# A change to a kernel

A Trainium2 kernel in Tile. Each change is traced through the code before it is run; then its result is given, and at the end why.

## The inputs

From the reference program:

~~~python
D_MODEL = 1024
BATCH = 1
SEQ = 512
DEPTH = 2
GRID_W = 64
CTX_LEN = 256
HEAD_DIM = 64
NA_HEADS = 8
NA_WIN_ROWS = 8
NA_WIN_COLS = 16
GQA_Q_HEADS = 8
GQA_KV_HEADS = 2
Q_BLOCK = 128
ROPE_THETA = 10000.0
ROPE_AXIS_DIM = HEAD_DIM // 2
NA_DIM = NA_HEADS * HEAD_DIM
GQA_Q_DIM = GQA_Q_HEADS * HEAD_DIM
GQA_KV_DIM = GQA_KV_HEADS * HEAD_DIM
ATT_SPLITS = (NA_DIM, 2 * NA_DIM, 3 * NA_DIM, 3 * NA_DIM + GQA_Q_DIM, 3 * NA_DIM + GQA_Q_DIM + GQA_KV_DIM)
ATT_IN = 3 * NA_DIM + GQA_Q_DIM + 2 * GQA_KV_DIM
RWKV_HEADS = 8
RWKV_HEAD = 64
RWKV_DIM = RWKV_HEADS * RWKV_HEAD
DECAY_LORA = 32
ICLR_LORA = 32
GATE_LORA = 96
RWKV_GN_EPS = 64e-5
RWKV_IN = 4 * RWKV_DIM
MLSTM_HEADS = 4
MLSTM_HEAD = 128
MLSTM_DIM = MLSTM_HEADS * MLSTM_HEAD
MLSTM_CHUNK = 64
MLSTM_IN = 4 * MLSTM_DIM + 4 * MLSTM_HEADS
REC_IN = RWKV_IN + MLSTM_IN
D_MIX = NA_DIM + GQA_Q_DIM
N_EXPERTS = 64
TOP_K = 6
EXPERT_FF = 256
SHARED_FF = 256
ROUTED_SCALE = 2.5
MOE_BLOCK = 128
N_REC_LAYERS = DEPTH // 2
~~~

The reference program's inputs, by name, type and shape:

~~~text
x: float32 [1, 512, 1024]
c: float32 [1, 1024]
ctx: float32 [1, 256, 1024]
c_ctx: float32 [1024]
ada_w: float32 [2, 1024, 6144]
ada_b: float32 [2, 6144]
ln_g: float32 [2, 2, 1024]
ln_b: float32 [2, 2, 1024]
mix_w_out: float32 [2, 1024, 1024]
att_w_in: float32 [1, 1024, 2304]
na_rpb: float32 [1, 8, 15, 31]
qk_gain: float32 [1, 2, 64]
rec_w_in: float32 [1, 1024, 4112]
rwkv_mu: float32 [1, 6, 512]
rwkv_w0: float32 [1, 2, 512]
rwkv_w1: float32 [1, 2, 512, 32]
rwkv_w2: float32 [1, 2, 32, 512]
rwkv_a0: float32 [1, 2, 512]
rwkv_a1: float32 [1, 2, 512, 32]
rwkv_a2: float32 [1, 2, 32, 512]
rwkv_g1: float32 [1, 512, 96]
rwkv_g2: float32 [1, 96, 512]
rwkv_kvec: float32 [1, 2, 512]
rwkv_rk: float32 [1, 8, 64]
rwkv_gn: float32 [1, 2, 512]
mlstm_gate_b: float32 [1, 4, 4]
mlstm_norm: float32 [1, 512]
moe_router: float32 [2, 1024, 64]
moe_bias: float32 [2, 64]
moe_w1: float32 [2, 64, 1024, 256]
moe_w3: float32 [2, 64, 1024, 256]
moe_w2: float32 [2, 64, 256, 1024]
shared_w1: float32 [2, 1024, 256]
shared_w3: float32 [2, 1024, 256]
shared_w2: float32 [2, 256, 1024]
~~~

## The kernel

This version passes the check below. Parts that the changes do not touch are left out, as marked.

~~~python
import math
from contextlib import ExitStack
import numpy as np
import concourse.bass as bass
import concourse.tile as tile
from concourse import mybir
F32 = mybir.dt.float32
F32R = mybir.dt.float32r
BF16 = mybir.dt.bfloat16
I32 = mybir.dt.int32
AF = mybir.ActivationFunctionType
OP = mybir.AluOpType
AX = mybir.AxisListType
PSUM = bass.MemoryType.PSUM
DRAM = bass.MemoryType.DRAM
D = 1024
KT = 8
NLAT = 512
NCTX = 256
NTOK = NLAT + NCTX
# ... lines 21 to 36 left out
    slot = np.broadcast_to(1 + p[None, :], (128, 128)).astype(np.float32)
# ... lines 38 to 49 left out
    off, parts, at = {}, [], 0
# ... lines 51 to 94 left out
    off, parts, at = {}, [], 0
# ... lines 96 to 110 left out
        at = (0, 64, 32, 96)[n]
# ... lines 112 to 131 left out
def layouts(inp):
# ... lines 133 to 140 left out
    a["ada_b"] = np.ascontiguousarray(g["ada_b"].reshape(2, 48, 128).transpose(2, 0, 1))
# ... lines 142 to 145 left out
    blocks = [np.concatenate([w[:, p * 128:(p + 1) * 128], w[:, 512 + p * 128:512 + (p + 1) * 128]], 1)
              for p in range(4)]
    va, qb = w[:, 1024:1536], w[:, 1536:2048]
    blocks += [va[:, :256], va[:, 256:], qb[:, :256], qb[:, 256:], w[:, 2048:2304]]
    a["att_w"] = np.stack([kmajor(b) for b in blocks])
# ... lines 151 to 154 left out
    wo = g["mix_w_out"].copy()
# ... lines 156 to 159 left out
    a["ln_cols"] = np.ascontiguousarray(a["ln"].reshape(2, 2, 2, KT, 128).transpose(4, 0, 1, 2, 3))
# ... lines 161 to 174 left out
def weave(*parts):
    at = [[0, n, late[0] if late else 0.0, g] for g, n, *late in parts]
    while at:
        a = min(at, key=lambda a: a[2] + (1 - a[2]) * (a[0] + 0.5) / a[1])
        a[0] += 1
        if next(a[3], "end") == "end":
            at.remove(a)
class Kern:
    def __init__(self, tc, ins, out, es):
        self.tc, self.nc, self.i, self.out, self.es = tc, tc.nc, ins, out, es
        nc = self.nc
        self.cst = es.enter_context(tc.tile_pool(name="cst", bufs=1))
        self.ps = es.enter_context(tc.tile_pool(name="ps", bufs=1, space=PSUM))
        self.dr = es.enter_context(tc.tile_pool(name="dr", bufs=1, space=DRAM))
        self.flip = 0
        carr, off = constants()
        ct = self.cst.tile([128, carr.shape[1]], F32, name="consts")
# ... lines 192 to 197 stand in the diff
    def pair(self, shape=(128, 1024), dtype=F32):
        return self.ps.tile(list(shape), dtype, name="pp", tag="pp", bufs=2)
    def copy(self, out, in_):
        self.flip ^= 1
        if self.flip:
            self.nc.scalar.copy(out, in_)
        else:
            self.nc.vector.tensor_copy(out, in_)
    def split(self, hi, lo, src):
        self.nc.scalar.copy(hi, src)
        self.nc.vector.tensor_tensor(lo, src, hi.bitcast(F32), op=OP.subtract)
    def mm3(self, out, l_hi, l_lo, r_hi, r_lo, start, stop):
        mm = self.nc.tensor.matmul
# ... lines 211 to 228 stand in the diff
        nc.sync.dma_start(w, self.i["ada_w"][layer, n])
        p = self.bank((128, 256))
        for a in range(2):
            for g in range(4):
                nc.tensor.matmul(p[32 * g:32 * g + 32], self.c32[:, 4 * a + g, :], w[:, 4 * a + g, :],
                                 start=a == 0, stop=a == 1, tile_position=(0, 32 * g))
        m = pool.tile([128, 256], F32, name="modp", tag="modp", bufs=bufs)
        nc.scalar.copy(m, p)
        pc = self.bank((128, 2, 2))
        for q in range(2):
            nc.tensor.matmul(pc[:, q, :], m[:, q * 128:(q + 1) * 128], self.k_sel2, start=True, stop=True)
        out = self.mod[layer][:, 2 * n:2 * n + 2, :]
        nc.vector.tensor_tensor(out, pc, self.ada_b[:, layer, 2 * n:2 * n + 2, None].to_broadcast([128, 2, 2]),
# ... lines 242 to 244 left out
    def mod_cols(self, layer, which, stream):
        return self.mod[layer][:, which * KT:(which + 1) * KT, stream]
    def row(self, pool, cols, name, bufs=None):
        nc = self.nc
        out = pool.tile([128, D], F32, name=name, tag=name, bufs=bufs or 1)
        for h in range(2):
            p = self.bank()
            for q in range(4):
                nc.tensor.matmul(p[:, q * 128:(q + 1) * 128], cols[:, 4 * h + q:4 * h + q + 1].to_broadcast([128, 128]),
                                 self.k_ident, start=True, stop=True)
            nc.scalar.copy(out[:, h * 512:(h + 1) * 512], p)
        return out
    def attention(self, mT):
# ... lines 258 to 263 stand in the diff
        with tc.tile_pool(name="ada", bufs=1) as adp:
            mod = self.mod[0]
            for n in range(8):
                self.ada(0, n, adp, 4)
            for j in range(KT):
                xT = adp.tile([128, NTOK], F32, name="xT", tag="xT", bufs=4)
                nc.sync.dma_start(xT, i["x_cols"][:, j])
                for s, sl in ((0, slice(0, NLAT)), (1, slice(NLAT, NTOK))):
                    h = adp.tile([128, NLAT], F32, name="h", tag="h", bufs=3)[:, :sl.stop - sl.start]
                    nc.vector.tensor_scalar(h, xT[:, sl], mod[:, 8 + j, s:s + 1], mod[:, j, s:s + 1],
                                            op0=OP.mult, op1=OP.add)
                    self.split(h_hi[:, j, sl], h_lo[:, j, sl], h)
        wp = es.enter_context(tc.tile_pool(name="attw", bufs=1))
# ... lines 277 to 291 left out
        def project_T(wb, c, p):
            cs = slice(c * 128, (c + 1) * 128)
            for sl in (slice(0, NLAT), slice(NLAT, NTOK)):
                for k in range(KT):
                    self.mm3(p[:, sl], wb[0][:, k, cs], wb[1][:, k, cs], h_hi[:, k, sl], h_lo[:, k, sl],
                             k == 0, k == KT - 1)
        HI, LO = slice(0, 64), slice(64, 128)
        def stack_q(p, half):
            q = ap.tile([128, NTOK], F32R, name="qs", tag="qs", bufs=3)
            a, b = (HI, LO) if half == 0 else (LO, HI)
            nc.scalar.copy(q[a], p[a])
            nc.vector.tensor_tensor(q[b], p[a], q[a].bitcast(F32), op=OP.subtract)
            return q
        def stack_k(p, half, pool, bufs):
            k1 = pool.tile([128, NTOK], F32R, name="k1", tag="k1", bufs=bufs)
            k2 = pool.tile([128, NTOK], F32R, name="k2", tag="k2", bufs=bufs)
            a, b = (HI, LO) if half == 0 else (LO, HI)
            nc.scalar.copy(k1[a], p[a])
            nc.scalar.copy(k1[b], p[a])
# ... lines 311 to 318 left out
        def transposed(p, n):
            out = ap.tile([128, 6, 128], F32, name="pT", tag="pT", bufs=4)[:, :n]
            for c0 in range(0, n, 4):
                c1 = min(n, c0 + 4)
                t = self.bank((128, 4, 128))[:, :c1 - c0]
                for c in range(c0, c1):
                    nc.tensor.transpose(t[:, c - c0, :], p[:, c * 128:(c + 1) * 128], self.k_ident)
                self.copy(out[:, c0:c1], t)
            return out
        def pv(po, pTs, v, cols, sums, pr):
# ... lines 329 to 331 left out
            for c in range(n):
                for s in range(2):
                    nc.tensor.matmul(po[s * 64:s * 64 + 64], v[c][:, cols[s]:cols[s] + 64], pTs[s][:, c, :],
                                     start=c == 0, stop=c == n - 1, tile_position=(0, 64 * s))
            for s in range(2):
                nc.tensor.matmul(pr[s * 64:s * 64 + 64], rs[:, s:s + 1].to_broadcast([128, 64]), self.k_ident,
                                 start=True, stop=True, tile_position=(0, 64 * s))
        def close_block(po, pr, out):
            r = ap.tile([128, 512], F32, name="r", tag="r", bufs=2)[:, :po.shape[-1]]
            nc.scalar.copy(r, pr)
            nc.vector.tensor_tensor(out, po, r, op=OP.mult)
        def ctx_queries(Q, K, v, cols, out):
            po, pR = self.bank((128, 256)), self.bank((128, 256))
            for b in range(2):
                qs = slice(NLAT + b * 128, NLAT + (b + 1) * 128)
                pTs, sums = [], small(2, "sum")
                for s in range(2):
                    S = self.bank((128, 256))
# ... lines 350 to 353 left out
                    P = ap.tile([128, NTOK], F32, name="P", tag="P", bufs=3)
# ... lines 355 to 358 left out
        bp = tc.alloc_tile_pool(name="gqa", bufs=1)
# ... lines 360 to 372 left out
        for b in range(3):
            wb = weights((8, 6, 7)[b])
            for t in range(6):
# ... lines 376 to 378 left out
                sq = bp.tile([128, 4, 64], F32, name="sq", tag="sq", bufs=2)[:, :n]
# ... lines 380 to 413 left out
        for g in range(4):
# ... lines 415 to 419 left out
            for b in range(4):
                pTs, sums = [], small(2, "sum")
                qs = slice(b * 128, (b + 1) * 128)
                for s in range(2):
                    S = self.pair((128, NTOK))
# ... lines 425 to 429 left out
                    P = ap.tile([128, NTOK], F32, name="P", tag="P", bufs=3)
# ... lines 431 to 437 left out
        np_ = es.enter_context(tc.tile_pool(name="na", bufs=1))
# ... lines 439 to 455 left out
        for g in range(4):
# ... lines 457 to 469 left out
            for b in range(4):
                pTs, sums = [], small(2, "sum")
                qs = slice(b * 128, (b + 1) * 128)
                for s in range(2):
                    S = self.bank()
                    scores(S[:, 0:256], Q[s], qs, K[s], slice(key0[b], key0[b] + 256))
                    scores(S[:, 256:512], Q[s], qs, K[s], slice(NLAT, NTOK))
                    sl = np_.tile([128, 256], F32, name="sl", tag="sl", bufs=3)
# ... lines 478 to 484 left out
                    P = ap.tile([128, NTOK], F32, name="P", tag="P", bufs=3)
# ... lines 486 to 508 left out
    def layer_tail(self, layer, mT, x_in, finish):
# ... lines 510 to 513 left out
        with ExitStack() as es:
# ... lines 515 to 530 left out
            rk = mo.tile([128, nt, NE], F32, name="rk")
# ... lines 532 to 542 left out
            slot = mo.tile([128, 128], BF16, name="slot")
# ... lines 544 to 626 left out
            wp = es.enter_context(tc.tile_pool(name="experts", bufs=1))
# ... lines 628 to 631 left out
            G = 4
# ... lines 633 to 675 left out
            g2 = [self.row(wp, self.mod_cols(layer, 5, s), f"g2_{s}") for s in streams]
# ... lines 677 to 757 left out
            for t in range(nt):
                y = wp.tile([128, D], F32, name="xg", tag="xg", bufs=3)
                nc.sync.dma_start(y, self.acc[layer][t * 128:(t + 1) * 128])
                nc.vector.tensor_tensor(y, y, g2[st[t]], op=OP.mult)
# ... lines 762 to 768 left out
    def swiglu_out(self, pool, ph, w, gate):
# ... lines 770 to 778 left out
        for f in range(2):
            nc.tensor.transpose(pt[:, f], h[:, f * 128:(f + 1) * 128], self.k_ident)
        py = self.pair()
        if gate is None:
            hT = pool.tile([128, 2, 128], F32, name="hsT", tag="hsT", bufs=2)
            self.copy(hT, pt)
# ... lines 785 to 800 left out
    def scratch(self):
# ... lines 802 to 806 left out
        for n in range(2):
# ... lines 808 to 810 left out
            if n:
                nc.sync.dma_start(self.rows[n][NLAT:NTOK].rearrange("(a p) d -> p a d", p=128),
                                  z[:, None, :].to_broadcast([128, 2, D]))
            nc.sync.dma_start(self.acc[n].rearrange("(a p) d -> p a d", p=128),
                              z[:, None, :].to_broadcast([128, 7, D]))
        zp.release()
    def recurrent(self, x, new_mT):
        tc, nc, i = self.tc, self.nc, self.i
        with ExitStack() as es:
            bp = es.enter_context(tc.tile_pool(name="rec", bufs=1))
            carr, off = constants_rec()
            ct = bp.tile([128, carr.shape[1]], F32, name="consts_rec")
# ... lines 823 to 828 left out
            rc = bp.tile([128, 53], F32, name="rec_cols")
            nc.sync.dma_start(rc, i["rec_cols"])
            cols = rc[:, 0:52].rearrange("p (a j) -> p a j", j=4)
            self.c_mu, self.c_w0, self.c_a0 = cols[:, 0:6], cols[:, 6:8], cols[:, 8:10]
            self.c_kv, self.c_rk, self.c_gb = cols[:, 10:12], cols[:, 12], rc[:, 52:53]
            mu2 = bp.tile([128, 2, 6, 4], F32, name="mu2")
            nc.vector.tensor_scalar(mu2[:, 0], self.c_mu, 0.5, None, op0=OP.mult)
            nc.vector.tensor_scalar(mu2[:, 1], self.c_mu, -1.0, 1.0, op0=OP.mult, op1=OP.add)
            kv1 = bp.tile([128, 4], F32, name="kv1")
            nc.vector.tensor_scalar(kv1, self.c_kv[:, 1], -1.0, 1.0, op0=OP.mult, op1=OP.add)
# ... lines 839 to 845 stand in the diff
            nkv = bp.tile([128, 4], F32, name="nkv")
            nc.vector.tensor_scalar(nkv, self.c_kv[:, 0], -1.0, None, op0=OP.mult)
            with ExitStack() as es2:
                ml = es2.enter_context(tc.tile_pool(name="ml", bufs=1))
# ... lines 850 to 858 stand in the diff
    def rec_project(self, es, x, ml, R, mu2):
        tc, nc, i = self.tc, self.nc, self.i
        CT, LT = slice(0, NCTX), slice(NCTX, NTOK)
        hp = es.enter_context(tc.tile_pool(name="rhT", bufs=1))
        h_hi = hp.tile([128, KT, NTOK], F32R, name="h_hi")
        h_lo = hp.tile([128, KT, NTOK], F32R, name="h_lo")
        mod = self.mod[1]
        with tc.tile_pool(name="rh", bufs=1) as rh:
            for j in range(KT):
                d = slice(j * 128, (j + 1) * 128)
                for s, sl, ts in ((1, CT, (4, 5)), (0, LT, (0, 1, 2, 3))):
                    n = len(ts)
                    p = self.bank((128, 4, 128))[:, :n]
                    for q, t in enumerate(ts):
                        nc.tensor.transpose(p[:, q], x[:, t, d], self.k_ident)
                    h = rh.tile([128, NLAT], F32, name="h", tag="h", bufs=3)[:, :n * 128]
                    if s == 0:
                        src = p.rearrange("p b (c r) -> p b c r", r=8)
                        dst = h.rearrange("p (r b c) -> p b c r", b=4, c=16)
                        for b in range(4):
                            nc.vector.tensor_scalar(dst[:, b], src[:, b], mod[:, 8 + j, s:s + 1],
                                                    mod[:, j, s:s + 1], op0=OP.mult, op1=OP.add)
                    else:
                        nc.vector.tensor_scalar(h, p.rearrange("p a b -> p (a b)"), mod[:, 8 + j, s:s + 1],
                                                mod[:, j, s:s + 1], op0=OP.mult, op1=OP.add)
                    self.split(h_hi[:, j, sl], h_lo[:, j, sl], h)
        wp = es.enter_context(tc.tile_pool(name="rw", bufs=1))
        tp = es.enter_context(tc.tile_pool(name="rt", bufs=1))
        def project(b, out, segs=(CT, LT)):
# ... lines 888 to 892 left out
            for sl in segs:
                p = self.bank()[:, :sl.stop - sl.start]
                for k in range(KT):
                    self.mm3(p, hi[:, k], lo[:, k], h_hi[:, k, sl], h_lo[:, k, sl], k == 0, k == KT - 1)
                out(sl, p)
        def shifted(b, segs):
            pad = tp.tile([128, NTOK + 4], F32, name="pad", tag="pad", bufs=2)
# ... lines 900 to 903 left out
            def out(sl, p):
                nc.scalar.copy(pad[:, at[sl.start]:at[sl.start] + sl.stop - sl.start], p)
            project(b, out, segs)
            sh = tp.tile([128, NTOK], F32, name="sh", tag="sh", bufs=2)
            cur = {}
            for sl in segs:
                a, n = at[sl.start], sl.stop - sl.start
                nc.gpsimd.tensor_tensor(sh[:, sl], pad[:, a - 1:a - 1 + n], pad[:, a + 1:a + 1 + n], op=OP.add)
                cur[sl.start] = (pad[:, a:a + n], sh[:, sl])
            return cur
        def mix(cur, n, j, sl, out):
            p, s = cur[sl.start]
            t = tp.tile([128, NLAT], F32, name="mt", tag="mt", bufs=2)[:, :sl.stop - sl.start]
            nc.scalar.activation(t, s, AF.Copy, scale=mu2[:, 0, n, j:j + 1])
            nc.vector.scalar_tensor_tensor(out, p, mu2[:, 1, n, j:j + 1], t, op0=OP.mult, op1=OP.add)
        lw = tp.tile([128, 4, 224], F32, name="lw")
        nc.sync.dma_start(lw, i["rec_low"])
        pl = self.pair((128, NTOK))
        pg = self.bank((96, NLAT))
        zs = []
        for j in range(4):
            cur = shifted(12 + j, (CT, LT))
            for n in (3, 4, 5):
                z = tp.tile([128, NTOK], F32, name="z", tag="z", bufs=2)
                for sl in ((CT, LT) if n < 5 else (LT,)):
                    mix(cur, n, j, sl, z[:, sl])
                    if n == 5:
                        nc.tensor.matmul(pg, lw[:, j, 128:224], z[:, sl], start=j == 0, stop=j == 3)
                    else:
                        a = 64 * (n - 3)
                        for c0 in (0, 256, 512):
                            if sl.start <= c0 < sl.stop:
                                nc.tensor.matmul(pl[a:a + 64, c0:c0 + 256], lw[:, j, a:a + 64], z[:, c0:c0 + 256],
                                                 start=j == 0 and c0 != 256, stop=j == 3, tile_position=(0, a),
                                                 skip_group_check=True)
        nc.scalar.activation(R["low"][0:64], pl[0:64], AF.Tanh)
        nc.vector.tensor_copy(R["low"][64:128], pl[64:128])
        nc.scalar.activation(R["sg"], pg, AF.Sigmoid)
        ss = R["rn"]
        for j in range(4):
            cur = shifted(j, (LT,))
            mix(cur, 0, j, LT, R["r"][:, j])
        pss = self.bank((128, 6, 8))
        for j in range(4):
            cur = shifted(4 + j, (CT, LT))
            for sl in (CT, LT):
                mix(cur, 1, j, sl, R["k"][:, j, sl])
            sq = tp.tile([128, NTOK], F32, name="z", tag="z", bufs=2)
            nc.scalar.activation(sq, R["k"][:, j], AF.Square, scale=self.c_kv[:, 0, j:j + 1])
            for t in range(6):
                nc.tensor.matmul(pss[:, t, 2 * j:2 * j + 2], sq[:, t * 128:(t + 1) * 128], self.k_bsel,
                                 start=True, stop=True)
        nc.vector.tensor_scalar(ss, pss, 1e-24, None, op0=OP.max)
        nc.scalar.activation(ss, ss, AF.Sqrt)
# ... lines 958 to 965 stand in the diff
        M["kT"] = flat[:, 0:3072].rearrange("p (h t) -> p h t", h=4)
# ... lines 967 to 973 stand in the diff
            project(20 + h, lambda sl, p: self.copy(M["kT"][:, h, sl], p))
            for t0 in (0, 3):
                p = self.bank((128, 3, 128))
                for t in range(3):
                    nc.tensor.transpose(p[:, t], M["kT"][:, h, (t0 + t) * 128:(t0 + t + 1) * 128], self.k_ident)
                self.copy(M["kt"][:, t0:t0 + 3, h], p)
            vT = tp.tile([128, NTOK], F32, name="z", tag="z", bufs=2)
            project(24 + h, lambda sl, p: self.copy(vT[:, sl], p))
            for t0 in (0, 3):
                p = self.bank((128, 3, 128))
                for t in range(3):
                    nc.tensor.transpose(p[:, t], vT[:, (t0 + t) * 128:(t0 + t + 1) * 128], self.k_ident)
                self.copy(M["v"][:, t0:t0 + 3, h, 0:128], p)
            project(16 + h, lambda sl, p: nc.scalar.activation(M["qT"][:, h], p, AF.Copy, scale=128.0 ** -0.5), (LT,))
        M["G"] = G = ml.tile([128, NTOK], F32, name="gates")
        project(32, lambda sl, p: nc.scalar.activation(G[:, sl], p, AF.Identity, bias=self.c_gb, scale=1.0))
        for h in range(4):
            project(28 + h, lambda sl, p: nc.scalar.activation(M["so"][:, h], p, AF.Sigmoid), (LT,))
        return M
    def mlstm(self, tp, M):
        nc = self.nc
        G = M["G"]
        neg = tp.tile([128, 2, 128], F32, name="neg")
        nc.sync.dma_start(neg, self.i["mlstm_order"])
        ROWS = (slice(0, 32), slice(32, 64))
        def rows(name, n=NTOK):
            return tp.tile([64, n], F32, name=name, tag=name, bufs=1)
        ig = G[0:64]
        fr, lf, t0 = rows("fr"), rows("lf"), rows("t0")
        nc.vector.tensor_copy(fr, G[64:128])
        nc.scalar.activation(t0, fr, AF.Abs)
        nc.scalar.activation(t0, t0, AF.Exp, scale=-1.0)
        nc.scalar.activation(t0, t0, AF.Ln, bias=1.0, scale=1.0)
        nc.vector.scalar_tensor_tensor(lf, fr, 0.0, t0, op0=OP.min, op1=OP.subtract)
        reset = t0
# ... lines 1009 to 1036 left out
        ws, wi = rows("t0"), rows("b")
        nc.vector.tensor_tensor(c6(ws), c6(g), mend[:, :, None].to_broadcast([64, 6, 128]), op=OP.subtract)
        nc.scalar.activation(ws, ws, AF.Exp)
        nc.vector.tensor_tensor(c6(wi), mst[:, :, None].to_broadcast([64, 6, 128]), c6(Mx), op=OP.subtract)
# ... lines 1041 to 1043 left out
        C = tp.tile([128, 4, 6, 64], F32, name="gcols")
        for n, src in enumerate((g, ws, wi, m)):
            p = self.bank((128, 6, 64))
            for c in range(6):
                nc.tensor.transpose(p[:, c], src[:, c * 128:(c + 1) * 128], self.k_ident[0:64, 0:64])
            self.copy(C[:, n], p)
        pw = self.bank((128, 8, 6))
        for hd in range(8):
            r = 32 * (hd // 4) + hd % 4
            nc.tensor.matmul(pw[:, hd], self.k_ident[0:64, r:r + 1].to_broadcast([64, 128]), wc, start=True, stop=True)
        WC = tp.tile([128, 8, 6], F32, name="wcb")
        nc.vector.tensor_copy(WC, pw)
        order = ([0, 1, 2, 3, 4, 5], [1, 0, 5, 4, 3, 2])
        cn, nM = {}, {}
# ... lines 1058 to 1065 left out
        for n in range(6):
            for h in range(4):
                for d in range(2):
                    c, r, hd = order[d][n], 32 * d + h, 4 * d + h
                    if c >= 2:
# ... lines 1071 to 1075 left out
                        ps = self.bank((128, 128))
# ... lines 1077 to 1100 left out
                    new = tp.tile([128, 129], F32, name="cn", tag=f"cn{h}{d}", bufs=2)
# ... lines 1102 to 1106 left out
    def mlstm_out(self, tp, M, mT):
# ... lines 1108 to 1112 left out
        for t in range(4):
            sq = tp.tile([128, 4, 128], F32, name="hq", tag="hq", bufs=2)
# ... lines 1115 to 1119 left out
        for t in range(4):
# ... lines 1121 to 1125 left out
            for h in range(4):
                dst = mT[:, 4 + h].rearrange("p (c r) -> p r c", r=8)[:, 2 * t:2 * t + 2]
# ... lines 1128 to 1130 left out
    def rwkv(self, R, kv1, nkv, mT, Y):
        tc, nc, i = self.tc, self.nc, self.i
        LAM = -math.exp(-0.5)
        mult, add = OP.mult, OP.add
        es = ExitStack()
        gp = es.enter_context(tc.tile_pool(name="rk", bufs=1))
        up = gp.tile([128, 512], F32, name="up")
        nc.sync.dma_start(up, i["rec_up"])
        g2 = gp.tile([96, 512], F32, name="g2")
# ... lines 1140 to 1146 left out
        flatA = self.dr.tile([2 * 8 * 8192 + 4096], F32, name="dA")
# ... lines 1148 to 1151 left out
        def blocks(f, n, b):
            at = n * 65536 + b * 1040
            return f[at:at + 65536].rearrange("(m s t) -> m s t", m=16, s=64)[:, 0:16, 0:16]
# ... lines 1155 to 1157 left out
        order = (list(range(12)), [3, 2, 1, 0] + list(range(11, 3, -1)))
        half = (slice(0, 64), slice(64, 128))
        FA, FR = (half[0], half[1]), (half[1], half[0])
        def chunk0(g, d):
            return min(order[d][2 * g:2 * g + 2])
        def tmp(name, bufs=2, shape=(128, 4, 128)):
            return gp.tile(list(shape), F32, name=name, tag=name, bufs=bufs)
# ... lines 1165 to 1168 left out
        def prep(g, d, P):
            lat = g >= 2
            t0 = 64 * chunk0(g, d)
# ... lines 1172 to 1174 left out
            for j in range(4):
                for n in range(2):
                    rg = 64 * n + 32 * d
                    nc.tensor.matmul(p[:, n, j], up[rg:rg + 32, j * 128:(j + 1) * 128],
                                     R["low"][rg:rg + 32, t0:t0 + 128], start=True, stop=True,
                                     tile_position=(rg, 0))
# ... lines 1181 to 1194 left out
            PL = tmp(f"PL{d}", 2, (128, 4, 2))
# ... lines 1196 to 1203 left out
            for j in range(4):
                for s in range(2):
                    nc.tensor.matmul(p[half[s], j], R["rn"][:, t0 // 128, 2 * j + s:2 * j + s + 1].to_broadcast([128, 64]),
                                     self.k_ident, start=True, stop=True, tile_position=(0, 64 * s))
            nc.vector.tensor_tensor(kk, kk, p, op=mult)
            yield
            ST = tmp(f"ST{d}", 2, (128, 2, 8, 128))
            BK = tmp("BK", 2, (128, 4, 2, 128))
            cj = lambda v, s: v[half[s]].rearrange("p j (c t) -> p c j t", c=2)
            jc = lambda v, s: v[half[s]].rearrange("p j (c t) -> p j c t", c=2)
            for s in range(2):
                dst = par(ST[half[s]], s)
                nc.vector.tensor_tensor(dst[:, :, :, FA[s]], cj(E1, s), cj(kk, s), op=mult)
                if lat:
                    nc.gpsimd.tensor_tensor(dst[:, :, :, FR[s]], cj(E3, s), cj(R["r"][:, :, ls], s), op=mult)
            yield
            bb, ke = aa, tmp("ke", 1)
# ... lines 1221 to 1225 left out
            nc.vector.tensor_tensor(ke, R["k"][:, :, ts], ke, op=mult)
            yield
            for s in range(2):
                nc.vector.tensor_tensor(BK[half[s], :, :, FR[s]], jc(ke, s), jc(E2, s), op=mult)
                nc.vector.tensor_tensor(BK[half[s], :, :, FA[s]], jc(bb, s), jc(E2, s), op=mult)
            yield
            if lat:
                q2 = tmp("E3", 1)
                nc.gpsimd.tensor_tensor(q2, ke, R["r"][:, :, ls], op=mult)
                nc.gpsimd.tensor_tensor(q2, q2, self.c_rk[:, :, None].to_broadcast([128, 4, 128]), op=mult)
                yield
                pb = self.bank((128, 2, 4))
                for q in range(2):
                    for j in range(4):
                        for s in range(2):
                            nc.tensor.matmul(pb[half[1 - s], q, j:j + 1], q2[:, j, 64 * q:64 * q + 64],
                                             self.k_bsel[:, s:s + 1], start=True, stop=True,
                                             tile_position=(0, 64 * (1 - s)))
                cb = t0 // 64 - 4
# ... lines 1245 to 1248 left out
            P.update(ST=ST, BK=BK, PL=PL)
        def pairs(g, d, P):
            lat = g >= 2
            ST, BK, PL = P["ST"], P["BK"], P["PL"]
            Aab = tmp("Aab", 4, (128, 2, 4, 64))
            Arb = tmp("Arb", 4, (128, 2, 4, 64)) if lat else None
            BT = tmp(f"BT{d}", 2, (128, 2, 4, 128))
            cs = [slice(0, 128) if lat else FA[s] for s in range(2)]
            for q in range(2):
                p = self.pair((128, 2, 4, 128))
                for j in range(4):
                    for s in range(2):
                        nc.tensor.matmul(p[:, s, j, cs[s]], BK[half[s], j, q], ST[half[s], q, 2 * j + s, cs[s]],
                                         start=True, stop=True, tile_position=(64 * s, 0))
                yield
                for s in range(2):
                    b, k = half[s], half[1 - s]
                    nc.scalar.copy(Aab[b, q], p[b, s, :, FA[s]])
                    mask = self.k_both[k, d, cs[s]]
                    nc.vector.tensor_tensor(par(ST[k], s)[:, q, :, cs[s]], p[k, s, :, cs[s]],
                                            mask[:, None].to_broadcast([64, 4, mask.shape[-1]]), op=mult)
                    if lat:
                        nc.scalar.copy(Arb[b, q], p[b, s, :, FR[s]])
                yield
            nc.sync.dma_start(square(flatA, d), Aab.rearrange("p c j t -> p (c j) t"))
            if lat:
                A8 = Arb.rearrange("p c j t -> p (c j) t")
                nc.gpsimd.tensor_tensor(A8, A8, self.k_incl[:, d, None].to_broadcast([128, 8, 64]), op=mult)
            A8 = Aab.rearrange("p c j t -> p (c j) t")
            nc.gpsimd.tensor_tensor(A8, A8, self.k_far[:, d, None].to_broadcast([128, 8, 64]), op=mult)
            nc.vector.tensor_tensor(BK, BK, PL[:, :, :, None].to_broadcast([128, 4, 2, 128]), op=mult)
            yield
            for q in range(2):
                p = self.bank((128, 4, 128))
                for j in range(4):
                    nc.tensor.transpose(p[:, j], BK[:, j, q], self.k_ident)
                nc.scalar.copy(BT[:, q], p)
# ... lines 1286 to 1299 stand in the diff
            for n in range(1, 16):
                pr = tmp("pr", 1, (128, 15, 16))[:, :n, :n]
                nc.vector.tensor_tensor(pr, T[:, 0:n, 0:n].rearrange("p m c -> p c m"),
                                        As[:, n, 0:n][:, None, :].to_broadcast([128, n, n]), op=mult)
                nc.vector.tensor_reduce(T[:, n, 0:n], pr, axis=AX.X, op=add)
                if n % 4 == 0:
                    yield
            nc.vector.tensor_copy(Tb[:, 1], T.rearrange("p a b -> p b a"))
            for d in range(2):
                for o in range(2):
                    for n in range(4):
                        nc.sync.dma_start(blocks(flatT, 2 * o + d, n), Tb[64 * d + 16 * n:64 * d + 16 * n + 16, o ^ d])
                for o in range(2):
                    nc.sync.dma_start(T0[:, o, d], square(flatT, 2 * o + d))
        def merge(g, d, P):
            Nm = P["A"].rearrange("p c j t -> p (c j) t")
            def prod(l, r):
                p = self.bank((128, 8, 64))
                for m in range(8):
                    for s in range(2):
                        nc.tensor.matmul(p[half[s], m], l[half[s], m], r[half[s], m], start=True, stop=True,
                                         tile_position=(64 * s, 64 * s))
                return p
            Q, W1, W2 = tmp("Q", 1, (128, 8, 64)), tmp("W1", 1, (128, 8, 64)), tmp("W2", 1, (128, 8, 64))
            nc.scalar.copy(Q, prod(Nm, T0[:, 0, d]))
            yield
            nc.vector.tensor_tensor(W1, prod(Q, T0[:, 1, d]), T0[:, 1, d], op=add)
            yield
            nc.scalar.copy(W2, prod(Q, W1))
            yield
            P["TT"] = TT = tmp(f"TT{d}", 2, (128, 8, 64))
            nc.vector.tensor_tensor(TT, prod(Q, W2), W1, op=add)
# ... lines 1332 to 1358 stand in the diff
                s = h % 2
                if lat:
                    nc.tensor.matmul(px[:, h], ST[:, q, h], V[:, h], start=h == 0, stop=False, skip_group_check=True)
                else:
                    nc.tensor.matmul(px[half[s], h], ST[:, q, h, FA[s]], V[:, h], start=True, stop=True,
                                     tile_position=(0, 64 * s))
            yield
            pxp = px.rearrange("p (j e) v -> p j e v", e=2)
            X = tmp(f"X{d}", 1, (128, 4, 64))
            for s in range(2):
                self.copy(X[half[s]], pxp[half[s], :, s])
            pu = self.bank((128, 4, 64))
            for j in range(4):
                for s in range(2):
                    nc.tensor.matmul(pu[half[s], j], TT[half[s], 4 * q + j], X[half[s], j], start=True, stop=True,
                                     tile_position=(64 * s, 64 * s))
            yield
            for s in range(2):
                self.copy(vpar(V, s)[half[s]], pu[half[s]])
            if n < 11:
                ps = self.bank((128, 4, 64))
                for j in range(4):
                    for s in range(2):
# ... lines 1382 to 1399 stand in the diff
                    for s in range(2):
                        nc.tensor.matmul(px[half[1 - s], 2 * j + s], P["R"][half[s], q, j], V[half[s], 2 * j + s],
                                         start=False, stop=True, tile_position=(64 * s, 64 * (1 - s)),
                                         skip_group_check=True)
                y = Y[:, c - 4]
                for s in range(2):
                    o = half[1 - s]
                    if n <= 7:
                        self.copy(y[o], pxp[o, :, s])
# ... lines 1409 to 1418 stand in the diff
            pg = self.bank((128, 256))
            for s in range(2):
                o = half[1 - s]
                nc.tensor.matmul(pg[o], R["sg"][:, lt], g2[:, 256 * s:256 * s + 256], start=True, stop=True,
                                 tile_position=(0, 64 * (1 - s)))
            st = tmp("st", 2, (128, 4, 4))
            mu, var = st[:, 0], st[:, 1]
            nc.vector.tensor_reduce(mu, y, axis=AX.X, op=add)
            nc.vector.tensor_scalar(mu, mu, 1.0 / 64, None, op0=mult)
            nc.vector.tensor_tensor(y, y, b4(mu), op=OP.subtract)
            yield
            sq = tmp("sq", 1, (128, 4, 64))
            nc.gpsimd.tensor_tensor(sq, y, y, op=mult)
            nc.vector.tensor_reduce(var, sq, axis=AX.X, op=add)
            nc.vector.tensor_scalar(var, var, 1.0 / 64, 64e-5, op0=mult, op1=add)
            nc.scalar.activation(var, var, AF.Sqrt)
            nc.vector.reciprocal(var, var)
            yield
            nc.vector.tensor_tensor(y, y, b4(var), op=mult)
            nc.gpsimd.tensor_tensor(y, y, gr[:, 0], op=mult)
            nc.gpsimd.tensor_tensor(y, y, gr[:, 1], op=add)
            for s in range(2):
                o = half[1 - s]
                nc.vector.tensor_tensor(sq[o], vpar(V, s)[o], bon[o, c, :, None].to_broadcast([64, 4, 64]), op=mult)
            yield
            nc.vector.tensor_tensor(y, y, sq, op=add)
            nc.vector.tensor_tensor(y, y, pg.rearrange("p (j v) -> p j v", j=4), op=mult)
            for s in range(2):
                o = half[1 - s]
                pt = self.bank((128, 2, 64))
                for k in range(2):
                    nc.tensor.transpose(pt[:, k], y[o, 2 * k:2 * k + 2].rearrange("p j v -> p (j v)"),
                                        self.k_ident[o, o])
                self.copy(mT[:, 2 * s:2 * s + 2].rearrange("p k (c r) -> p k r c", r=8)[:, :, c], pt)
            yield
        P = {(g, d): {} for g in range(8) for d in range(2)}
        def run(g, d):
            for n in (2 * g, 2 * g + 1):
                yield from step(n, d, P[g, d], P[(n + 1) // 2, d])
        def then(*parts):
            for p in parts:
# ... lines 1460 to 1484 stand in the diff
        k.attention(mT)
        def rows_of(src):
            def x_in(pool, t, c):
                x = pool.tile([128, 256], F32, name="x_in", tag="x_in", bufs=2)
                nc.sync.dma_start(x, src[t * 128:(t + 1) * 128, c])
                return x
            return x_in
        def keep(t, x):
            if t < 4:
                nc.sync.dma_start(xs[t * 128:(t + 1) * 128], x)
        x = k.layer_tail(0, mT, rows_of(ins["x_tok"]), keep)
        def new_mT():
            b = k.big.tile([128, 6144], F32, name="mT", tag="big")
            return (b[:, :4096].rearrange("p (a b) -> p a b", a=KT),
                    b[:, 4096:].rearrange("p (a b c) -> p a b c", a=8, b=4))
        mT = k.recurrent(x, new_mT)
# ... lines 1501 to 1503 left out
        k.layer_tail(1, mT, rows_of(xs), store)
def kernel(**inputs):
    import concourse.bacc as _bacc
    from concourse.bass_utils import run_bass_kernel_spmd as _run
# ... lines 1508 to 1517 left out
~~~

## The check

Each version is built for the chip and then run in the instruction-level simulator with its race detector on. The run must end, and the outputs must be finite and agree with the reference within bounds. A version can fail by a data race, a semaphore race, a deadlock, NaN or inf, wrong values, a read of memory that it has not written, or a refusal by the build. The simulator fills memory that was never written with NaN and refuses most reads of bytes that still belong to an earlier tile. Tile gives a tile its slot at its first write; tiles of one tag take their slots in the order in which the code first writes them, while other ready work may be reordered; a deadlock over slots is found when the kernel is built.

## Change 1, to the kernel above

~~~diff
--- before.py
+++ after.py
@@ -192,6 +192,9 @@
         nc.sync.dma_start(ct, ins["consts"])
         for k, (at, n) in off.items():
             setattr(self, "k_" + k, ct[:, at:at + n])
+        self.mod = [self.cst.tile([128, 48, 2], F32, name=f"mod{n}") for n in range(2)]
+        self.ln_cols = self.cst.tile([128, 2, 2, 2, KT], F32, name="ln_cols")
+        nc.sync.dma_start(self.ln_cols, ins["ln_cols"])
         self.k_aux = self.k_aux.rearrange("p (t m) -> p t m", t=6)
     def bank(self, shape=(128, 512), dtype=F32):
         return self.ps.tile(list(shape), dtype, name="pb", tag="pb", bufs=4)
@@ -211,18 +214,15 @@
         mm(out, l_hi, r_hi, start=start, stop=False)
         mm(out, l_hi, r_lo, start=False, stop=False)
         mm(out, l_lo, r_hi, start=False, stop=stop)
-    def silu_c(self):
+    def silu_c(self, pool):
         nc = self.nc
-        raw = self.cst.tile([128, KT, 2], F32, name="c_raw")
+        raw = pool.tile([128, KT, 2], F32, name="c_raw")
         nc.sync.dma_start(raw, self.i["c_cols"])
-        self.c32 = self.cst.tile([128, KT, 32], F32, name="c32")
+        self.c32 = pool.tile([128, KT, 32], F32, name="c32")
         nc.vector.memset(self.c32, 0.0)
         nc.scalar.activation(self.c32[:, :, 0:2], raw, AF.Silu)
-        self.ada_b = self.cst.tile([128, 2, 48], F32, name="ada_b")
+        self.ada_b = pool.tile([128, 2, 48], F32, name="ada_b")
         nc.sync.dma_start(self.ada_b, self.i["ada_b"])
-        self.mod = [self.cst.tile([128, 48, 2], F32, name=f"mod{n}") for n in range(2)]
-        self.ln_cols = self.cst.tile([128, 2, 2, 2, KT], F32, name="ln_cols")
-        nc.sync.dma_start(self.ln_cols, self.i["ln_cols"])
     def ada(self, layer, n, pool, bufs):
         nc = self.nc
         w = pool.tile([128, KT, 256], F32, name="ada_w", tag="ada_w", bufs=bufs)
@@ -258,6 +258,7 @@
         tc, nc, i = self.tc, self.nc, self.i
         es = ExitStack()
         ap = es.enter_context(tc.tile_pool(name="att", bufs=1))
+        self.silu_c(ap)
         hp = es.enter_context(tc.tile_pool(name="hT", bufs=1))
         h_hi = hp.tile([128, KT, NTOK], F32R, name="h_hi")
         h_lo = hp.tile([128, KT, NTOK], F32R, name="h_lo")
@@ -839,7 +840,7 @@
             R = {}
             R["r"] = bp.tile([128, 4, NLAT], F32, name="r")
             R["k"] = bp.tile([128, 4, NTOK], F32, name="k")
-            R["v"] = bp.tile([128, 4, NTOK], F32, name="v")
+            R["v"] = bp.tile([128, 12, 8, 64], F32, name="v")
             R["low"] = bp.tile([128, NTOK], F32, name="low")
             R["sg"] = bp.tile([96, NLAT], F32, name="sg")
             R["rn"] = bp.tile([128, 6, 8], F32, name="rn")
@@ -850,9 +851,9 @@
                 with ExitStack() as es3:
                     M = self.rec_project(es3, x, ml, R, mu2)
                 with tc.tile_pool(name="mls", bufs=1) as tp:
+                    M["h"] = tp.tile([128, 4, 4, 128], F32, name="mh")
                     self.mlstm(tp, M)
-                mT, Y = new_mT()
-                with tc.tile_pool(name="mlo", bufs=1) as tp:
+                    mT, Y = new_mT()
                     self.mlstm_out(tp, M, mT)
             self.rwkv(R, kv1, nkv, mT, Y)
         return mT
@@ -958,8 +959,18 @@
         nc.vector.reciprocal(ss, ss)
         for j in range(4):
             cur = shifted(8 + j, (CT, LT))
+            vT = tp.tile([128, NTOK], F32, name="z", tag="z", bufs=2)
             for sl in (CT, LT):
-                mix(cur, 2, j, sl, R["v"][:, j, sl])
+                mix(cur, 2, j, sl, vT[:, sl])
+            for t0 in (0, 4):
+                n = min(4, 6 - t0)
+                p = self.bank((128, 4, 128))
+                for t in range(n):
+                    nc.tensor.transpose(p[:, t], vT[:, (t0 + t) * 128:(t0 + t + 1) * 128], self.k_ident)
+                for s in range(2):
+                    dst = R["v"][64 - 64 * s:128 - 64 * s].rearrange("p (t q) h v -> p t q h v", q=2)
+                    for q in range(2):
+                        self.copy(dst[:, t0:t0 + n, q, 2 * j + s], p[64 * q:64 * q + 64, 0:n, 64 * s:64 * s + 64])
         M = {}
         big = self.big.tile([128, 6, D], F32, name="mk", tag="big")
         flat = big.rearrange("p a b -> p (a b)")
@@ -967,7 +978,6 @@
         M["kt"] = flat[:, 3072:6144].rearrange("p (t h d) -> p t h d", t=6, h=4)
         M["qT"] = ml.tile([128, 4, NLAT], F32, name="qT")
         M["v"] = ml.tile([128, 6, 4, 129], F32, name="v1")
-        M["h"] = ml.tile([128, 4, 4, 128], F32, name="mh")
         M["so"] = ml.tile([128, 4, NLAT], F32, name="so")
         nc.gpsimd.memset(M["v"][:, :, :, 128:129], 1.0)
         for h in range(4):
@@ -1286,14 +1296,12 @@
                 yield
             P.update(BT=BT, A=Aab, R=Arb)
         def invert(g):
-            Ab = tmp("Ab", 1, (128, 16, 16))
-            for d in range(2):
+            As = tmp("As", 1, (128, 16, 16))
+            Tb = tmp("Tb", 1, (128, 2, 16, 16))
+            for d, dst in ((0, Tb[:, 1]), (1, As)):
                 for n in range(4):
-                    nc.sync.dma_start(Ab[64 * d + 16 * n:64 * d + 16 * n + 16], blocks(flatA, d, n))
-            As = tmp("As", 1, (128, 16, 16))
-            nc.vector.tensor_copy(As[0:64], Ab[0:64].rearrange("p s t -> p t s"))
-            nc.vector.tensor_copy(As[64:128], Ab[64:128])
-            Tb = tmp("Tb", 1, (128, 2, 16, 16))
+                    nc.sync.dma_start(dst[64 * d + 16 * n:64 * d + 16 * n + 16], blocks(flatA, d, n))
+            nc.vector.tensor_copy(As[0:64], Tb[0:64, 1].rearrange("p s t -> p t s"))
             T = Tb[:, 0]
             nc.vector.memset(T, 0.0)
             nc.vector.memset(T.rearrange("p a b -> p (a b)")[:, 0:256:17], 1.0)
@@ -1332,27 +1340,14 @@
         state = [None, None]
         def vpar(V, s):
             return V.rearrange("p (j e) v -> p j e v", e=2)[:, :, s]
-        def values(n, d):
-            c = order[d][n]
-            V = tmp(f"V{d}", 2, (128, 8, 64))
-            p = self.bank((128, 4, 128))
-            for j in range(4):
-                nc.tensor.transpose(p[0:64, j], R["v"][:, j, 64 * c:64 * c + 64], self.k_ident)
-            for s in range(2):
-                self.copy(vpar(V, s)[half[1 - s]], p[0:64, :, half[s]])
-            return V
-        Vn = [None, None]
         def step(n, d, P, Pn):
             c = order[d][n]
             q = c - chunk0(n // 2, d)
             lat = c >= 4
+            V = R["v"][:, c]
             if n == 0:
-                Vn[d] = values(n, d)
                 for s in range(2):
-                    nc.gpsimd.memset(vpar(Vn[d], s)[half[s]], 0.0)
-            V = Vn[d]
-            if n < 11:
-                Vn[d] = values(n + 1, d)
+                    nc.gpsimd.memset(vpar(V, s)[half[s]], 0.0)
             ST, BT, TT = P["ST"], P["BT"], P["TT"]
             px = self.bank((128, 8, 64))
             for h in range(8):
@@ -1382,18 +1377,18 @@
                         nc.tensor.matmul(ps[half[s], j], BT[:, q, j, half[s]], V[:, 2 * j + s], start=True, stop=True,
                                          tile_position=(0, 64 * s))
                 yield
-                S = tmp(f"S{d}", 1, (128, 4, 64))
-                if n == 0:
-                    nc.vector.tensor_copy(S, ps)
-                else:
-                    nc.vector.tensor_tensor(S, state[d], ps, op=add)
                 cn = order[d][n + 1]
+                qn = cn - chunk0((n + 1) // 2, d)
+                old, state[d] = state[d], tmp(f"PS{d}", 1, (128, 4, 64))
                 for s in range(2):
-                    self.copy(vpar(Vn[d], s)[half[s]], S[half[s]])
-                qn = cn - chunk0((n + 1) // 2, d)
-                PS = tmp(f"PS{d}", 2, (128, 4, 64))
-                nc.vector.tensor_tensor(PS, S, Pn["PL"][:, :, qn:qn + 1].to_broadcast([128, 4, 64]), op=mult)
-                state[d] = PS
+                    S = vpar(R["v"][:, cn], s)[half[s]]
+                    if n == 0:
+                        nc.vector.tensor_copy(S, ps[half[s]])
+                    else:
+                        nc.vector.tensor_tensor(S, old[half[s]], ps[half[s]], op=add)
+                for s in range(2):
+                    nc.gpsimd.tensor_tensor(state[d][half[s]], vpar(R["v"][:, cn], s)[half[s]],
+                                            Pn["PL"][half[s], :, qn:qn + 1].to_broadcast([64, 4, 64]), op=mult)
                 yield
             if lat:
                 for j in range(4):
@@ -1409,10 +1404,8 @@
                     else:
                         nc.vector.tensor_tensor(y[o], y[o], pxp[o, :, s], op=add)
                 yield
-            if n >= 8:
-                yield from out(c - 4, V)
-        def out(c, V):
-            y = Y[:, c]
+        def out(c):
+            y, V = Y[:, c], R["v"][:, c + 4]
             lt = slice(64 * c, 64 * c + 64)
             b4 = lambda v: v[:, :, None].to_broadcast([128, 4, 64])
             gr = gn.rearrange("p a (j v) -> p a j v", j=4)
@@ -1460,25 +1453,28 @@
                 yield from p
         def part(f, g, d, n, late=0.0):
             return (f(g, d, P[g, d]), n, late) if g < 6 else (iter(()), 1, 0)
+        def outs(*chunks):
+            for c in chunks:
+                yield from out(c - 4)
         weave(part(prep, 0, 0, 8))
         weave(part(pairs, 0, 0, 7), part(prep, 0, 1, 8))
         weave(part(pairs, 0, 1, 7), part(prep, 1, 0, 8))
         weave((invert(0), 5, 0.2), part(pairs, 1, 0, 7), part(prep, 1, 1, 8))
         weave(part(pairs, 1, 1, 7), part(prep, 2, 0, 8), (then(merge(0, 0, P[0, 0]), run(0, 0)), 13, 0.4),
               part(merge, 0, 1, 4, 0.7))
-        for g in range(6):
-            weave((run(g, 1), 12 + 8 * (g >= 4), 0.0), part(pairs, g + 2, 0, 7), part(prep, g + 2, 1, 8),
-                  *([(invert(g + 1), 5, 0.3)] if g < 5 else []))
-            if g < 5:
-                weave(part(pairs, g + 2, 1, 7), part(prep, g + 3, 0, 8),
-                      (then(merge(g + 1, 0, P[g + 1, 0]), run(g + 1, 0)), 15, 0.4), part(merge, g + 1, 1, 4, 0.7))
+        for g in range(4):
+            weave((run(g, 1), 12, 0.0), part(pairs, g + 2, 0, 7), part(prep, g + 2, 1, 8), (invert(g + 1), 5, 0.3))
+            weave(part(pairs, g + 2, 1, 7), part(prep, g + 3, 0, 8),
+                  (then(merge(g + 1, 0, P[g + 1, 0]), run(g + 1, 0)), 15, 0.4), part(merge, g + 1, 1, 4, 0.7))
+        weave((invert(5), 5, 0.0), (run(4, 1), 12, 0.0), (outs(8, 9), 10, 0.3))
+        weave((then(merge(5, 0, P[5, 0]), run(5, 0)), 15), (then(merge(5, 1, P[5, 1]), run(5, 1)), 15), (outs(7, 6), 10, 0.0))
+        weave(*[(outs(c), 5) for c in (10, 11, 5, 4)])
         es.close()
 def body(tc, ins, out):
     nc = tc.nc
     with ExitStack() as es:
         k = Kern(tc, ins, out, es)
         k.big = es.enter_context(tc.tile_pool(name="big", bufs=1))
-        k.silu_c()
         k.scratch()
         xs = k.dr.tile([NLAT, D], F32, name="xs")
         mT = k.big.tile([128, KT, NTOK], F32, name="mT", tag="big")
~~~

### Trace

1. The diff, in order.
 - `__init__`: `mod` and `ln_cols` are made in `cst`, with the `ln_cols` DMA there.
 - `silu_c(pool)`: `c_raw`, `c32` and `ada_b` move to a given pool, which is `ap` ("att").
 - `R["v"]`: shape becomes [128,12,8,64]; `rec_project` fills it by transposes through tag "z" and bank tag "pb".
 - `M["h"]` moves to "mls"; `mlstm_out` uses the same pool.
 - `invert`: `Ab` goes, and `Tb[:,1]` is the staging.
 - `step`: `values` and the tags V0/V1 and S0/S1 go; values and states live in `R["v"][:, c]`; PS0/PS1 drop to bufs=1; a GpSimd multiply is added.
 - `out`: taken out of `step`, reads `R["v"]`.
 - Schedule: g=0..3 are looped, then three closing weaves. In the second of them both `merge(5,0)` and `merge(5,1)` run together.

2. Constants pools. `mod` is written by `ada`, `ln_cols` by its DMA, both under names that exist from `__init__`. `self.silu_c(ap)` stands before `self.ada(0, n, adp, 4)`. Is `ada_b` read after "att" closes? The calls for layer 1 and for n of 8 and up are in left-out lines, so this stays undecided.

3. Filling `R["v"]`. For t0=0, n=4 and for t0=4, n=2: all six 128-token tiles are covered. `p` is 4*128*4 = 2048 bytes, one bank. Row 64q+i of tile t is token 128t+64q+i, so its chunk is 2t+q, which is `dst[:, t, q]`. Channels 64s..64s+63 of block j are head 2j+s. The removed code put s=0 in `half[1]` and s=1 in `half[0]`; `R["v"][64 - 64 * s:128 - 64 * s]` gives 64:128 and 0:64. Copies run on ScalarE and VectorE, both of which may read PSUM. `vT` is fully written by `mix` over CT and LT before the transposes. The fill closes.

4. Space. `R["v"]` grows from 12288 to 24576 bytes per partition. In the projection phase `M["h"]` gives back 8192; in the rwkv phase V tags give back 8192, S tags 2048, PS 2048 and `Ab` 1024, more than 12288. The totals cannot be formed from the printed lines. The tags of `mlstm_out` in "mls" are partly left out, so a clash of names is undecided.

5. `invert`. Rows 0:64 of `Tb[:,1]` come from four DMAs of `flatA` block d=0, and `tensor_copy(As[0:64], Tb[0:64, 1]...)` reads exactly those rows. Rows 64:128 of `As` come from the other four. `Tb[:,1]` is rewritten whole by `nc.vector.tensor_copy(Tb[:, 1], T...)` before the output DMAs. Tile orders that overwrite behind the read. It closes.

6. `step`, engines and slots. `nc.gpsimd.tensor_tensor(state[d][half[s]], ...)` takes `R["v"]` and PL, both SBUF; the Trainium skill's PSUM page forbids GpSimd only with PSUM operands. `S` reads one PSUM input, `ps`, on VectorE. With PS bufs=1: does the new tile block the old one's read? Its first write is the GpSimd multiply, and both reads of `old` come earlier in code. No cycle there.

7. `step`, shared storage. Both directions store their state in the same bytes, partitions `half[s]`, heads 2j+s of chunk cn. Does one direction's live state get overwritten?
 - `run(0,0)` does c=0,1 and leaves its state in chunk 2.
 - `run(0,1)` then does c=3 with cn=2: `S = vpar(R["v"][:, cn], s)[half[s]]` overwrites chunk 2. At c=2 `self.copy(vpar(V, s)[half[s]], pu[half[s]])` overwrites it again.
 - `run(1,0)` starts at c=2 and its `px` contracts ST with `V[:, h]`, now holding the other direction's U.
 - In the latents: `run(3,0)` does c=6,7 and leaves state in chunk 8. `run(3,1)` does c=9 with cn=8, then c=8. `run(4,0)` reads chunk 8 afterwards, in the later weave.
 Tile orders these accesses by code order, so there is no race, but the value is wrong. Chunk 8 feeds `Y` directly. `state[d]` still has the right decayed copy, yet `px` does not read it. This is a fault of wrong values if the kernel runs.

8. Closing weaves, data. `outs(8,9)` needs d=0 steps 8,9 (`run(4,0)`) and d=1 steps 7,6 (`run(3,1)`): both earlier. `outs(7,6)` needs `run(4,1)`, done. In the last weave chunks 10,11,5,4 follow `run(5,*)`. `run(5,*)` at n=11 looks up `P[6,d]`, which exists in `range(8)`. Those orders close.

9. Closing weaves, slots. `merge` allocates `tmp("Q", 1, ...)`, W1 and W2, one slot each, for both directions under the same tags. Formerly `merge(g+1,0)` started at 0.4 with n=15: its picks have keys 0.42, 0.46, 0.50, 0.54, all below 0.7, where `merge(g+1,1)` starts. The first was through with Q before the second began.
 Now both parts have n=15 and late 0. Keys: A (d=0) 0.033, B (d=1) 0.033, outs 0.05, A 0.1, B 0.1, A 0.167. Ties go to the first. The code order is:
 - A1: bank, Q_A copied.
 - B1: bank, Q_B copied.
 - outs: `pg` bank.
 - A2: `prod(Q, T0)` into a bank, W1_A.
 - B2: `prod(Q, T0)` with Q_B into a bank, W1_B.
 - A3: `prod(Q, W1)` with Q_A into a bank.
 - B3, then A4: `prod(Q, W2)` with Q_A.

10. Can this be scheduled? Q_B's first write needs Q_A's single slot, so it needs A4's matmuls, the last readers of Q_A. A4 needs W2_A, so A3 too. All products use tag "pb", whose tiles are first written in code order, so A3's bank cannot be written before B2's. B2's bank is written by matmuls that read Q_B. The cycle is: Q_B waits for A4, A4 for A3, A3's bank for B2's bank, B2 for Q_B. Other ready work may be moved, but none of it frees Q_A. Four banks do not help, since the order within the tag binds even with slots free. W1 shows the same pattern: W1_B, written at B2, needs W1_A released, which A4's `op=add` with W1 reads last.

11. Weighing. Two faults stand. The shared state of step 7 gives wrong finite values, but only in a run. The slot cycle of step 10 lies on every schedule that keeps the tag order, and is found while the kernel is built, before any value exists. The undecided items of steps 2 and 4 rest on unseen lines and carry little weight. The forecast is a deadlock over Q (and W1) in the weave of `merge(5,0)` with `merge(5,1)`; wrong values would follow were that not met.

Verdict before the run: it deadlocks (chance of passing: 3 in 100).

### Result

The version deadlocked.

~~~text
DeadlockException: Deadlock detected!
Tile Q_22733 (needed by I-22753, InstTensorCopy from kernel.py::1332) is waiting for a slot of tag 'Q' (without tag= or offset=, a tile's tag is its name) of pool 'rk' (bufs=1); all of that tag's slots are held by Q_22712.
If the tiles on a line above must be live at the same time, raise bufs= for their tag or give some of them another tag.
  line 1510, in kernel: with tile.TileContext(nc) as tc:
~~~

## Trying a fix

Step 10 found it: Q_22733, direction 1's tile, needs at line 1332 the bufs=1 slot of Q_22712, direction 0's. The second merge must start after the first ends. Step 7's hidden fault needs states held outside `R["v"]` until their own step reads them.

~~~diff
--- before.py
+++ after.py
@@ -1338,5 +1338,5 @@
             P["TT"] = TT = tmp(f"TT{d}", 2, (128, 8, 64))
             nc.vector.tensor_tensor(TT, prod(Q, W2), W1, op=add)
-        state = [None, None]
+        state, held = [None, None], [None, None]
         def vpar(V, s):
             return V.rearrange("p (j e) v -> p j e v", e=2)[:, :, s]
@@ -1349,4 +1349,7 @@
                 for s in range(2):
                     nc.gpsimd.memset(vpar(V, s)[half[s]], 0.0)
+            else:
+                for s in range(2):
+                    self.copy(vpar(V, s)[half[s]], held[d][half[s]])
             ST, BT, TT = P["ST"], P["BT"], P["TT"]
             px = self.bank((128, 8, 64))
@@ -1381,13 +1384,10 @@
                 qn = cn - chunk0((n + 1) // 2, d)
                 old, state[d] = state[d], tmp(f"PS{d}", 1, (128, 4, 64))
-                for s in range(2):
-                    S = vpar(R["v"][:, cn], s)[half[s]]
-                    if n == 0:
-                        nc.vector.tensor_copy(S, ps[half[s]])
-                    else:
-                        nc.vector.tensor_tensor(S, old[half[s]], ps[half[s]], op=add)
-                for s in range(2):
-                    nc.gpsimd.tensor_tensor(state[d][half[s]], vpar(R["v"][:, cn], s)[half[s]],
-                                            Pn["PL"][half[s], :, qn:qn + 1].to_broadcast([64, 4, 64]), op=mult)
+                held[d] = S = tmp(f"S{d}", 1, (128, 4, 64))
+                if n == 0:
+                    nc.vector.tensor_copy(S, ps)
+                else:
+                    nc.vector.tensor_tensor(S, old, ps, op=add)
+                nc.gpsimd.tensor_tensor(state[d], S, Pn["PL"][:, :, qn:qn + 1].to_broadcast([128, 4, 64]), op=mult)
                 yield
             if lat:
@@ -1468,5 +1468,5 @@
                   (then(merge(g + 1, 0, P[g + 1, 0]), run(g + 1, 0)), 15, 0.4), part(merge, g + 1, 1, 4, 0.7))
         weave((invert(5), 5, 0.0), (run(4, 1), 12, 0.0), (outs(8, 9), 10, 0.3))
-        weave((then(merge(5, 0, P[5, 0]), run(5, 0)), 15), (then(merge(5, 1, P[5, 1]), run(5, 1)), 15), (outs(7, 6), 10, 0.0))
+        weave((then(merge(5, 0, P[5, 0]), run(5, 0)), 15), (then(merge(5, 1, P[5, 1]), run(5, 1)), 15, 0.4), (outs(7, 6), 10, 0.0))
         weave(*[(outs(c), 5) for c in (10, 11, 5, 4)])
         es.close()
~~~

Direction 0's fourth pick has key 0.233 and direction 1's first 0.42, so Q, W1 and W2 are free by then. Each state enters its chunk only in its own step. The S tags cost 2048 bytes; the rwkv phase stays about 448 below the passing kernel. Risks are the four woven `outs` over `st` and `sq`, where no cycle was counted, and the unseen readers of `ada_b`. Chance of passing: 77 in 100.

The patched version passed the check.

The pass confirms that a late start of 0.4 cures the deadlock; it was not run on a chip. "The second merge must start after the first ends" is too strict: where 6144 more bytes per partition fit, separate tags for `Q`, `W1` and `W2` per direction would also remove the wait; that was not run. No run tested the `held` hunk alone. The patch gives up some overlap of the two merges and the dropped S tags. The last weave's four `outs`, over two `st` slots and one `sq` slot, passed unchanged.

## Why change 1 failed

The deciding rule is the check's: a slot is taken at the first write, and tiles of one tag are first written in code order. Two merges that alternate therefore tie the single slots of `Q` and `W1` to the order of the `pb` banks.

Before the change, the loop's late starts kept them apart: `merge(g + 1, 0, ...)` started at 0.4 and `part(merge, g + 1, 1, 4, 0.7)` at 0.7, so direction 0 had finished with both tiles before direction 1 wrote them.

On a chip. The build stops while the instructions are being ordered, so no program exists and nothing reaches a chip.

The trace in hindsight. Steps 9 and 10 decided it, and the keys they give and the cycle recount correctly; the message confirms Q, while the W1 cycle is not reported. Step 9's list leaves out the second pick of `outs`, with key 0.15, which comes before direction 0's third at 0.167; that piece takes no `pb` bank, so the cycle is unchanged.

Step 7's overwrite stands in the code: direction 1 rewrites the state halves of chunks 2 and 8 before direction 0 reads them. The patched version removes it. Step 7's "a fault of wrong values if the kernel runs" and step 11's "wrong values would follow were that not met" are not established as failures of the check, as the build stopped before any value existed.

Steps 2 and 4 rested on left-out lines. The pass settles that `ada_b` and the space do not fail there. Step 4 also left out the bytes that `c_raw`, `c32` and `ada_b` free in `cst`. Step 8 tested only data order, not the slots of `pg`, `st` and `sq`.

To carry over. When a schedule change makes two generators that share single-slot tags run side by side, work out their pick keys. Where the second writes a slot before the first's last read of it in code order, follow what that last read needs, counting the bank tag's code order as an edge. The build deadlocks only if that chain comes back to the second's write; otherwise the write merely waits, as with the `sq` slot in the last weave.
